# A change to a kernel

A Trainium2 kernel in Tile. Each change is traced through the code before it is run; then its result is given, and at the end why.

## The inputs

From the reference program:

~~~python
D_MODEL = 1024
BATCH = 1
SEQ = 2048
DEPTH = 2
N_MEM = 256
N_MIXERS = 2
N_A = (DEPTH + 1) // 2
N_B = DEPTH // 2
MIX_WIDTH = D_MODEL
MEM_HEADS = 4
MEM_HEAD_DIM = MIX_WIDTH // 4 // MEM_HEADS
MEM_WIDTH = MEM_HEADS * MEM_HEAD_DIM
MIXER_WIDTH = MIX_WIDTH - MEM_WIDTH
GLA_HEADS = 4
GLA_DV = MIXER_WIDTH // GLA_HEADS
GLA_DK = GLA_DV // 2
GLA_HK = GLA_HEADS * GLA_DK
GLA_GATE_RANK = 16
GLA_GATE_TAU = 16.0
GLA_CHUNK = 64
GLA_IN = 2 * GLA_HK + MIXER_WIDTH + GLA_GATE_RANK + MEM_WIDTH + MIX_WIDTH
DIL_GROUPS = ((128, 1), (512, 4), (2048, 16))
DIL_HEADS = 6
DIL_HEAD_DIM = MIXER_WIDTH // DIL_HEADS
DIL_IN = len(DIL_GROUPS) * 3 * MIXER_WIDTH + MEM_WIDTH + MIX_WIDTH
ROPE_THETA = 500000.0
ROPE_DIM = DIL_HEAD_DIM // 4
NORM_EPS = 1e-6
kernel_name = "hybrid_gla_dilated_memxattn"
_drawn_inputs = setup_inputs
def setup_inputs(seed: int = 0) -> dict:
    key = jax.random.key(seed)
    ks = jax.random.split(key, 16)
    f32 = jnp.float32
    nrm = lambda k, shape, scale: jax.random.normal(k, shape, f32) * scale
    return {
        "x": nrm(ks[0], (BATCH, SEQ, D_MODEL), 1.0),
        "mem": nrm(ks[1], (BATCH, N_MEM, D_MODEL), 1.0),
        "mem_norm_w": 1.0 + nrm(ks[2], (D_MODEL,), 0.02),
        "norm_w": 1.0 + nrm(ks[3], (DEPTH, D_MODEL), 0.02),
        "w_memkv": nrm(ks[4], (DEPTH, D_MODEL, 2 * MEM_WIDTH), D_MODEL ** -0.5),
        "w_out": nrm(ks[5], (DEPTH, MIX_WIDTH, D_MODEL), MIX_WIDTH ** -0.5),
        "w_in_a": nrm(ks[6], (N_A, D_MODEL, GLA_IN), D_MODEL ** -0.5),
        "w_gate_up": nrm(ks[7], (N_A, GLA_GATE_RANK, GLA_HK), GLA_GATE_RANK ** -0.5),
        "b_gate": nrm(ks[8], (N_A, GLA_HK), 0.1),
        "gla_norm_w": 1.0 + nrm(ks[9], (N_A, GLA_DV), 0.02),
        "w_in_b": nrm(ks[10], (N_B, D_MODEL, DIL_IN), D_MODEL ** -0.5),
        "final_norm_w": 1.0 + nrm(ks[11], (D_MODEL,), 0.02),
    }
def setup_inputs(seed=0):
    import zlib
    import numpy as np
    out = dict(_drawn_inputs(seed))
    spreads = {}
    factors = {'mem_norm_w': 8.0,
     'norm_w': 3.057,
     'b_gate': 2.872,
     'gla_norm_w': 5.984,
     'final_norm_w': 2.829}
    for name, (base, spread) in spreads.items():
        noise = np.random.default_rng([zlib.crc32(name.encode()), seed]).standard_normal(out[name].shape)
        drawn = base * np.exp(spread * noise) if base else spread * noise
        out[name] = __import__('jax').numpy.asarray(drawn.astype(out[name].dtype))
    for name, factor in factors.items():
        out[name] = (out[name] * factor).astype(out[name].dtype)
    return out
~~~

## The kernel

This version passes the check below. Parts that the changes do not touch are left out, as marked.

~~~python
import math
from contextlib import ExitStack
import concourse.bass as bass
import concourse.tile as tile
from concourse import mybir
F32 = mybir.dt.float32
F32R = mybir.dt.float32r
F16 = mybir.dt.float16
BF16 = mybir.dt.bfloat16
I32 = mybir.dt.int32
AF = mybir.ActivationFunctionType
ALU = mybir.AluOpType
AX = mybir.AxisListType
P = 128
T = 2048
D = 1024
KT = 8
NB = 16
EPS = 1e-6
HA = 4
DK = 96
DV = 192
NMEM = 256
SQ = 2.0 ** -16
SP = 2.0 ** 14
# ... lines 26 to 31 stand in the diff
    nc = tc.nc
    PE, V, A, G, SY = nc.tensor, nc.vector, nc.scalar, nc.gpsimd, nc.sync
    uid = [0]
    def tl(pool, shape, dt, tag):
        uid[0] += 1
        return pool.tile(shape, dt, name=f"{tag}_{uid[0]}", tag=tag)
    def pool(name, bufs=1, side="left", space=None):
        kw = {"space": space} if space is not None else {"side": side}
        return tc.tile_pool(name=name, bufs=bufs, **kw)
    PS = bass.MemoryType.PSUM
    ps_mm = ctx.enter_context(pool("ps_mm", 2, space=PS))
    ps_tr = ctx.enter_context(pool("ps_tr", 2, space=PS))
# ... lines 44 to 48 left out
    sp = ctx.enter_context(pool("small", 4))
# ... lines 50 to 58 left out
    id16 = tl(cp, [P, P], F16, "id16")
# ... lines 60 to 64 left out
    def col(n=1):
        ncol[0] += n
        return cols[:, ncol[0] - n:ncol[0]]
    eps = col()
    G.memset(eps, EPS)
    tiny = col()
    G.memset(tiny, 2.0 ** -40)
    lscale = col()
    G.memset(lscale, math.log(2.0 ** 13))
    one1 = col()
# ... lines 75 to 77 left out
    def pow2(dst_s, dst_inv, src, lo, target):
        e = tl(sp, [P, 1], F32, "p2e")
        V.tensor_scalar(out=e, in0=src, scalar1=lo, scalar2=None, op0=ALU.max)
        V.tensor_scalar(out=e.bitcast(I32), in0=e.bitcast(I32), scalar1=0x7F800000,
                        scalar2=None, op0=ALU.bitwise_and)
        V.tensor_scalar(out=dst_inv, in0=e, scalar1=1.0 / target, scalar2=None, op0=ALU.mult)
        V.reciprocal(dst_s, dst_inv)
    def colsum(src):
        t = bank(ps_tr)
        PE.matmul(t[:, 0:1], ones, src, start=True, stop=True)
        return t[:, 0:1]
    def norm_scale(raw, junk, cps, dve_sq=False):
        rm = tl(sp, [P, 2], F32, "rm")
        for i in range(2):
            hv = raw[:, 4 * i:4 * i + 4, :]
            if dve_sq and i == 1:
                V.tensor_tensor_reduce(out=junk[i], in0=hv, in1=hv, scale=1.0, scalar=0.0, op0=ALU.mult,
                                       op1=ALU.add, accum_out=rm[:, i:i + 1])
            else:
                A.activation(out=junk[i], in_=hv, func=AF.Square, accum_out=rm[:, i:i + 1])
        rb = tl(sp, [P, 1], BF16, "rb")
        V.tensor_tensor(out=rb, in0=rm[:, 0:1], in1=rm[:, 1:2], op=ALU.add)
        tot = bank(cps)[:, 0:1]
        PE.matmul(tot, ones, rb, start=True, stop=True)
        s = tl(sp, [P, 1], F32, "ws")
        A.activation(out=s, in_=tot, func=AF.Ln, bias=tiny)
        A.activation(out=s, in_=s, func=AF.Exp, scale=-0.5, bias=lscale)
        V.tensor_scalar(out=s.bitcast(I32), in0=s.bitcast(I32), scalar1=0x7F800000, scalar2=None,
                        op0=ALU.bitwise_and)
        inv = col()
        V.reciprocal(inv, s)
        return s, inv
    def load_w(wt, srcs, n, invh, staging, tag, cps, dve_sq=False):
        raw = tl(staging, [P, KT, n], F32, tag)
# ... lines 112 to 116 left out
        s, inv = norm_scale(raw, [wt[:, 1, 4 * i:4 * i + 4, :].bitcast(BF16) for i in range(2)], cps, dve_sq)
# ... lines 118 to 130 left out
        A.activation(out=t, in_=ss, func=AF.Ln, scale=1.0 / dim, bias=eps)
        A.activation(out=t, in_=t, func=AF.Exp, scale=-0.5)
# ... lines 133 to 136 left out
        A.activation(out=j, in_=x, func=AF.Square, accum_out=ss)
# ... lines 138 to 145 left out
    def split_P(src, n, hl, pt):
        fl = hl.rearrange("p a n -> p (a n)")
        hi, lo = fl[:, :n], fl[:, n:2 * n]
        A.activation(out=hi, in_=src, func=AF.Copy)
# ... lines 150 to 154 left out
        PE.matmul(o, sh, mh, start=first, stop=False)
        PE.matmul(o, sh, ml, start=False, stop=False)
        PE.matmul(o, sl, mh, start=False, stop=last)
# ... lines 158 to 161 left out
    def mem_kv(i, memT, spools):
# ... lines 163 to 168 left out
        for j, w in ((0, wk), (1, wv)):
# ... lines 170 to 175 left out
            rm = tl(sp, [P, 1], BF16, "rb")
            V.tensor_reduce(out=rm, in_=t, axis=AX.X, op=ALU.max, apply_absolute_value=True)
            tot = colsum(rm)
            s = tl(sp, [P, 1], F32, "ws")
            inv = col()
# ... lines 181 to 187 left out
    def load_mem(i, pl, invs, iq, flip=False):
# ... lines 189 to 197 left out
        sc = col()
        V.tensor_scalar(out=sc, in0=iq, scalar1=invs[0], scalar2=0.125 / SQ, op0=ALU.mult, op1=ALU.mult)
# ... lines 200 to 205 left out
        A.activation(out=q2[:, :, 0, :], in_=tv, func=AF.Copy, scale=SQ)
        V.scalar_tensor_tensor(out=q2[:, :, 1, :], in0=tv, scalar=SQ, in1=q2[:, :, 0, :], op0=ALU.mult,
                               op1=ALU.subtract)
# ... lines 209 to 216 left out
    def mem_scores(mem, qmT, wk, tg, hls):
        kk, kl, vm, sc, nsc, ov = mem
# ... lines 219 to 221 left out
        for hh in range(2):
# ... lines 223 to 236 left out
            hl = tl(hls[hh][0], [P, 2, 512], F16, hls[hh][1]) if isinstance(hls[hh], tuple) else hls[hh]
            ps.append(split_P(p_, 512, hl, p_.bitcast(F16).rearrange("p (a n) -> p a n", n=P)))
        return ps, den
    def mem_pv(mem, sd, om, po):
        kk, kl, vm, sc, nsc, ov = mem
# ... lines 242 to 244 left out
        for hh in range(2):
            pth, ptl = ps[hh]
            for jj in range(2):
                j = hh * 2 + jj
                for m in range(2):
                    ts = slice((jj * 2 + m) * P, (jj * 2 + m + 1) * P)
# ... lines 251 to 256 left out
        V.tensor_scalar(out=den, in0=den, scalar1=ov, scalar2=None, op0=ALU.mult)
        A.activation(out=om, in_=o[:, 256:512], func=AF.Copy)
        V.tensor_tensor(out=om, in0=o[:, 0:256], in1=om, op=ALU.add)
        omv = om.rearrange("p (h d) -> p h d", h=4)
        V.tensor_tensor(out=omv, in0=omv, in1=den.unsqueeze(2).to_broadcast([P, 4, 64]), op=ALU.mult)
    def silu(ps, n, inv, neg, dst, wk, etag="e"):
# ... lines 263 to 268 left out
        A.activation(out=e[:, :n], in_=e[:, :n], func=AF.Exp)
        A.activation(out=e[:, :n], in_=e[:, :n], func=AF.Ln, bias=one1)
        A.activation(out=e[:, :n], in_=e[:, :n], func=AF.Exp, scale=-1.0)
# ... lines 272 to 276 left out
    def neg_of(inv):
        t = col()
        V.tensor_scalar(out=t, in0=inv, scalar1=-1.0, scalar2=None, op0=ALU.mult)
        return t
# ... lines 281 to 296 left out
    wp = pa_ctx.enter_context(pool("wpa", 5))
# ... lines 298 to 300 left out
    def norm_w_scaled(i, p_, apply=True):
# ... lines 302 to 304 left out
        V.tensor_reduce(out=m, in_=nwb, axis=AX.X, op=ALU.max, apply_absolute_value=True)
        s = tl(sp, [P, 1], F32, "ws")
        inv = col()
# ... lines 308 to 312 left out
        V.tensor_scalar(out=nwb, in0=nwb, scalar1=s, scalar2=None, op0=ALU.mult)
        return nwb, inv
    with ExitStack() as c1:
# ... lines 316 to 329 left out
        def ga(b):
# ... lines 331 to 336 left out
            def emit(k0, k1_, t):
                hi = hT[:, 0, k0:k1_, :].rearrange("p k n -> p (k n)")
# ... lines 339 to 358 left out
        for r0 in (0, 32, 64):
# ... lines 360 to 365 left out
        V.tensor_reduce(out=bmix, in_=gnw, axis=AX.X, op=ALU.max, apply_absolute_value=True)
        wgu = tl(k0, [96, 384], F32R, "wgu")
        A.activation(out=wgu, in_=wraw, func=AF.Copy)
        V.tensor_tensor(out=wgu[64:96, :], in0=wraw[64:96, :], in1=wgu[64:96, :].bitcast(F32),
                        op=ALU.subtract)
# ... lines 371 to 461 left out
        def gla1(b, r):
# ... lines 463 to 465 left out
            def heads(t):
# ... lines 467 to 486 left out
        def gla2(b, r, aq, S):
# ... lines 488 to 505 left out
            for h in range(HA):
                A.activation(out=oj, in_=ob[h // 2][:, (h % 2) * DV:(h % 2 + 1) * DV], func=AF.Square,
                             accum_out=ss[:, h:h + 1])
            r4 = rstd_of(ss, 4, DV)
            og = tl(k1, [P, 768], F32, "og")
# ... lines 511 to 558 left out
    h2T = tl(h2p, [P, 2, KT, T], F16, "h2T")
    with ExitStack() as c2:
# ... lines 561 to 565 left out
        gneg = [neg_of(i) for _, i in w2[1:]]
        mem0 = load_mem(0, ca, kvi[0], iqm)
        V.tensor_scalar(out=bmix, in0=bmix, scalar1=14.0, scalar2=None, op0=ALU.mult)
        bv = tl(sp, [P, 1], F32, "rm")
        V.tensor_scalar(out=bv, in0=kvi[0][1], scalar1=2.0 ** 14, scalar2=None, op0=ALU.mult)
        V.tensor_tensor(out=bmix, in0=bv, in1=bmix, op=ALU.max)
        mhs = ((stg, "stg"), (sga, "stg"))
        def a2_q(b):
            hT = tl(k1, [P, 2, KT, P], F16, "hT")
            SY.dma_start(hT, hT_d[b])
            pq = bank(ps_mm)
            proj(pq[:, :256], hT, wqm, 0, 256)
            qm = split_qm(pq[:, :256], k2)
# ... lines 579 to 581 left out
        def a2_gate(hT):
            sg = tl(k1, [P, D], F32, "sg")
            for gh in range(2):
                pg = bank(ps_mm)
                for j in range(2):
                    proj(pg[:, j * 256:(j + 1) * 256], hT, w2[1 + gh * 2 + j][0], 0, 256)
                silu(pg, 512, [w2[1 + gh * 2 + j][1] for j in range(2)],
                     gneg[gh * 2:gh * 2 + 2], sg[:, gh * 512:(gh + 1) * 512], k2)
            gm = tl(sp, [P, 1], F32, "gm")
            V.tensor_reduce(out=gm, in_=sg, axis=AX.X, op=ALU.max, apply_absolute_value=True)
            V.tensor_tensor(out=gm, in0=gm, in1=bmix, op=ALU.mult)
            st = tl(sp, [P, 1], F32, "stok")
            it = tl(sp, [P, 1], F32, "itok")
            pow2(st, it, gm, 2.0 ** -40, 2.0 ** 14)
            return sg, st, it
        def a2_branch(b, om, sg, st):
            og = tl(k2, [P, 768], F32, "og")
            SY.dma_start(og, og_d[b])
            V.scalar_tensor_tensor(out=sg[:, 0:768], in0=og, scalar=st, in1=sg[:, 0:768], op0=ALU.mult,
                                   op1=ALU.mult)
            V.scalar_tensor_tensor(out=sg[:, 768:1024], in0=om, scalar=st, in1=sg[:, 768:1024], op0=ALU.mult,
                                   op1=ALU.mult)
            bT = tl(k2, [P, 2, KT, P], F16, "bT")
            def emit(k0, k1_, t):
                hi = bT[:, 0, k0:k1_, :].rearrange("p k n -> p (k n)")
                A.activation(out=hi, in_=t, func=AF.Copy)
                V.tensor_tensor(out=bT[:, 1, k0:k1_, :].rearrange("p k n -> p (k n)"), in0=t, in1=hi,
                                op=ALU.subtract)
            split_T(sg, KT, emit)
            return bT
        def a2_out(b, bT, it):
            cj = tl(sp, [P, 4], F32, "cj")
            V.tensor_scalar(out=cj, in0=iwo, scalar1=it, scalar2=None, op0=ALU.mult)
            xt = tl(k1, [P, D], F32, "x")
            SY.dma_start(xt, x[b * P:(b + 1) * P, :])
            for gh in range(2):
                po = bank((ps_o, ps_x)[gh])
                for j in range(2):
                    jj = gh * 2 + j
                    proj(po[:, j * 256:(j + 1) * 256], bT, wo[jj][0], 0, 256)
                    V.scalar_tensor_tensor(out=xt[:, jj * 256:(jj + 1) * 256], in0=po[:, j * 256:(j + 1) * 256],
                                           scalar=cj[:, jj:jj + 1], in1=xt[:, jj * 256:(jj + 1) * 256],
                                           op0=ALU.mult, op1=ALU.add)
            SY.dma_start(x1_d[b * P:(b + 1) * P, :], xt)
            return xt
        def a2_h2(b, xt):
# ... lines 628 to 639 stand in the diff
                    SY.dma_start(a21_d[:, hl, :, x * P:(x + 1) * P], h2T[:, hl, 0:4, b * P:(b + 1) * P])
        def a2_sums(i):
            b = i // 4 * 8 + i % 4
            (h11, l11), (h12, l12), (h21, l21), (h22, l22) = (
                [h2T[:, hl, 4 * k:4 * k + 4, d * P:(d + 1) * P] for hl in range(2)] for d in (b, b + 4) for k in (0, 1))
            x, s = (ag[:, y].rearrange("p a n -> p (a n)").bitcast(F32).rearrange("p (k n) -> p k n", k=4)
                    for y in (1, 2))
            def split(t, name, o, eng):
                o = o.rearrange("p a (k n) -> p a k n", k=4)
                A.activation(out=o[:, 0], in_=t, func=AF.Copy)
                eng.tensor_tensor(out=o[:, 1], in0=t, in1=o[:, 0], op=ALU.subtract)
                SY.dma_start(s_d[name][:, i], o)
# ... lines 652 to 658 stand in the diff
            split(x, "S3", os_[1], V)
            V.tensor_tensor(out=s, in0=s, in1=h11, op=ALU.subtract)
            V.tensor_tensor(out=s, in0=s, in1=l11, op=ALU.subtract)
            split(s, "S2", os_[2], V)
            V.tensor_tensor(out=s, in0=h12, in1=s, op=ALU.subtract)
            V.tensor_tensor(out=s, in0=s, in1=l12, op=ALU.add)
            split(s, "S4", ag[:, 3], V)
        hT, om = a2_q(0)
        for j in range(4):
            wt = tl(wo_p, [P, 2, KT, 256], F16, f"wo{j}")
            wo.append((wt, load_w(wt, [(0, a["w_out"][0, :, j * 256:(j + 1) * 256])], 256, None,
                                  (stg, sga)[j % 2], "stg", ps_tr)))
        iwo = col(4)
        for j in range(4):
            V.tensor_copy(iwo[:, j:j + 1], wo[j][1])
        as_ = tl(stg, [P, 4, 2, 512], F16, "stg")
        ag = tl(sga, [P, 4, 2, 512], F16, "stg")
        mhs = (as_[:, 0], ag[:, 0])
        gt = a2_gate(hT)
        xt = None
        for b in range(NB):
            bT = a2_branch(b, om, gt[0], gt[1])
            it = gt[2]
            if b + 1 < NB:
                hT, om = a2_q(b + 1)
                gt = a2_gate(hT)
            xo = a2_out(b, bT, it)
            if b > 0:
                a2_h2(b - 1, xt)
                if b in SUMS_AT:
                    a2_sums(SUMS_AT.index(b))
            xt = xo
        a2_h2(NB - 1, xt)
# ... lines 692 to 696 left out
    def perm(t, g):
        return t if g == 0 else t.rearrange("p (l f) -> p f l", f=GROUPS[g][0])
    def fold(t, g):
        return t if g == 0 else t.rearrange("p (f l) -> p f l", f=GROUPS[g][0])
    def gdst(t, g, c):
        if g == 0:
            return t[:, c * 512:(c + 1) * 512]
        f = GROUPS[g][0]
        n = 512 // f
        return t.rearrange("p (f l) -> p f l", f=f)[:, :, c * n:(c + 1) * n]
    c3 = ctx.enter_context(ExitStack())
    wp = c3.enter_context(pool("wpb", 6))
    fsc = {}
    def wbase(u):
        return u[1] * 2304 + u[0] * 256
    def pair_raw(c0s, now=True):
        d = dict(raw=tl(stg, [P, KT, 256], F32, "stg"), w=[], m=len(c0s), c0=c0s)
        if now:
            for j in range(d["m"]):
                pair_load(d, j)
        return d
    def pair_load(d, j):
# ... lines 719 to 743 stand in the diff
        V.reciprocal(inv, s)
# ... lines 745 to 754 stand in the diff
        for k in range(KT):
            mm3(t, w[:, 0, k], w[:, 1, k], h2T[:, 0, k, cs], h2T[:, 1, k, cs], k == 0, k == KT - 1)
        return t
    heads = [((h // 2, g), h % 2) for h in range(6) for g in (2, 1, 0)]
    GATE2 = [7680, 7680 + P]
    def head_cols(n):
        if n == len(heads):
            return GATE2[1:]
        u, i = heads[n]
        return [wbase(u) + i * P, wbase(u) + 768 + i * P]
    with ExitStack() as cv:
        cv.enter_context(tc.manual_schedule(engines={mybir.EngineType.PE}))
# ... lines 767 to 772 left out
        H = T // 2
        Ss = {n: tl(svp, [P, 8, 2, 4, P], F16, n) for n in ("S1", "S2", "S4")}
        def c2(shape=(512,)):
            return tl(c2p, [P, *shape], F32, "c2")
        def quad(i, k, hl, x, n=1):
            t0 = x // 4 * 1024 + i * 512 + x % 4 * P
            return h2T[:, hl, 4 * k:4 * k + 4, t0:t0 + n * P]
        def f32q(i, k, x, eng):
            t = c2((4, P))
            eng.tensor_tensor(out=t, in0=quad(i, k, 0, x), in1=quad(i, k, 1, x), op=ALU.add)
            return t
        def split(t, hi, lo, eng):
            A.activation(out=hi, in_=t, func=AF.Copy)
            eng.tensor_tensor(out=lo, in0=t, in1=hi, op=ALU.subtract)
        def sums(x):
            x21 = f32q(1, 0, x, G)
            s = f32q(1, 1, x, V)
            V.tensor_tensor(out=s, in0=s, in1=x21, op=ALU.add)
            split(s, Ss["S1"][:, x, 0], Ss["S1"][:, x, 1], V)
            x11 = f32q(0, 0, x, G)
            V.tensor_tensor(out=s, in0=s, in1=x11, op=ALU.subtract)
            split(s, Ss["S2"][:, x, 0], Ss["S2"][:, x, 1], V)
            x12 = f32q(0, 1, x, V)
            V.tensor_tensor(out=s, in0=x12, in1=s, op=ALU.subtract)
            split(s, Ss["S4"][:, x, 0], Ss["S4"][:, x, 1], V)
            G.tensor_tensor(out=x21, in0=x11, in1=x21, op=ALU.subtract)
            split(x21, quad(1, 0, 0, x), quad(1, 0, 1, x), G)
        def load_s(xs):
            for n, t in Ss.items():
                SY.dma_start(t[:, xs], s_d[n][:, xs])
        def load_s3(x):
            for hl in range(2):
                SY.dma_start(quad(1, 0, hl, x), s_d["S3"][:, x, hl])
        COMBOS = ("B11", "T2", "T1", "T3", "B21", "T4", "B22")
        def set_raw(c0):
            raw = tl(stg, [P, KT, 256], F32, "stg")
            v = w_in_b[:, c0:c0 + 256].rearrange("(k p) n -> p k n", p=P)
            for k0 in (0, 4):
                SY.dma_start(raw[:, k0:k0 + 4, :], v[:, k0:k0 + 4, :])
            src = {f"B{r + 1}{q + 1}": raw[:, 4 * r:4 * r + 4, q * P:(q + 1) * P] for r in range(2) for q in range(2)}
            return dict(raw=raw, src=src, w={}, at=0)
        def set_norm(d, cps):
            d["t"] = tl(wp, [P, 2, 2, 4, P], F16, "w")
            j = d["t"][:, 0].rearrange("p a k n -> p (a k n)").bitcast(BF16).rearrange("p (k n) -> p k n", k=4)
            d["s"], d["inv"] = norm_scale(d["raw"], [j, j], cps)
            V.tensor_tensor(out=d["inv"], in0=d["inv"], in1=invh1, op=ALU.mult)
# ... lines 819 to 870 left out
        def out_v(u, h, c, t):
            g = u[1]
            vh = tl(vv_, [P, 2, 512], F16, "vh")
            hi, lo = fold(vh[:, 0], g), fold(vh[:, 1], g)
# ... lines 875 to 878 left out
            dst = v_d[u[0], g, h]
# ... lines 880 to 919 left out
        def mem_out(c):
            for pr in range(2):
                sg = msg[c][pr]
# ... lines 923 to 931 left out
        def gate4(c):
            t = proj_t(wg4["w"][0], c)
            e, sg = c2(), c2()
# ... lines 935 to 938 left out
            V.scalar_tensor_tensor(out=sg, in0=t, scalar=wg4["inv"][0], in1=e, op0=ALU.mult, op1=ALU.mult)
# ... lines 940 to 979 left out
        after = None
        for n, (kind, key, c0) in enumerate(sets):
            if kind == "v":
                fsc[key] = col()
                V.tensor_scalar(out=fsc[key], in0=cur["inv"], scalar1=1.0 / SQ, scalar2=None, op0=ALU.mult)
            end = n + 1 == len(sets)
            for cc in range(2):
                p_ = n * 2 + cc - 1
                def side(i):
                    if cc == 0 and i == 5:
                        (pair_norm if end else set_norm)(nxt, ps_tr)
                    if not end:
                        if cc == 0 and i in (5, 6):
                            set_diff(nxt, ("T1", "T2")[i - 5])
                        if cc == 1:
# ... lines 995 to 1000 left out
                            if i == 4:
                                nx[0] = set_raw(sets[n + 2][2]) if n + 2 < len(sets) else pair_raw(head_cols(0))
                    elif cc == 1 and i < 2:
                        pair_split(nxt, i)
                    if end and cc == 1 and i == 1:
                        nx[0] = pair_raw(head_cols(1))
                    if i == 4:
                        if 0 <= p_ - 1 < NB:
# ... lines 1009 to 1011 left out
                    if i == 5 and 0 <= p_ < NB:
                        mem_a(p_)
                        mem_q(p_ + 1)
                    if i == 1 and 1 < p_ < NB + 2 and p_ % 4 == 1:
# ... lines 1016 to 1022 left out
                sblock(cur["w"], cc, cur["inv"] if kind == "g" else SQ, side, done)
                if end:
                    for hl in range(2):
                        SY.dma_start(h2T[:, hl, 0:4, H * cc + 512:H * cc + 1024],
                                     a21_d[:, hl, :, cc * 512:(cc + 1) * 512])
            cur, nxt = nxt, nx[0]
    c4 = c3.enter_context(ExitStack())
    c4.enter_context(tc.manual_schedule(engines={mybir.EngineType.PE}))
# ... lines 1031 to 1034 left out
    rope = [tl(cb, [P, T // 2], F32, f"rope{x}") for x in range(2)]
    for x in range(2):
        for q in range(2):
            for y in range(2):
                SY.dma_start(rope[x][64 * q + 32 * y:64 * q + 32 * y + 32, :], a["rope"][64 * q + 32 * x:64 * q + 32 * x + 32, :])
    gk = c4.enter_context(pool("gk", 1))
    pk = c4.enter_context(pool("pk", 4))
    vp = c4.enter_context(pool("vp", 2))
    bk = c4.enter_context(pool("bk", 1))
    qp = c4.enter_context(pool("qp", 2))
    def load_v(n, x):
        u, i = heads[n]
# ... lines 1047 to 1078 stand in the diff
        sc, nsc = hd["sc"], hd["nsc"]
        js = [step * 2, step * 2 + 1]
        ns = hd["ns"]
        if js[0] % ns == 0:
            hd["st"][js[0] // ns] = tl(sp, [P, 2 * ns], F32, f"st{ns}")
        st = hd["st"][js[0] // ns]
        jc = js[0] % ns
        s = bank(ps_g)
        mx = tl(sp, [P, 2], F32, "mx")
        pm = tl(pk, [P, 512], F32, "pm")
        ws = []
        at = 0
        slots = []
        for jj, j in enumerate(js):
            w = 2 if j % nb > 0 else 1
            ws.append(w)
            o = s[:, at:at + w * P]
            qs = slice(j * P, (j + 1) * P)
            ks = slice((j + 1 - w) * P, (j + 1) * P)
            mm3(o, q[:, 0, qs], q[:, 1, qs], k_[:, 0, ks], k_[:, 1, ks], True, True)
            slots += [(jj, hf, at // P + hf) for hf in range(w)]
            at += w * P
        at = 0
        for jj, w in enumerate(ws):
            V.tensor_tensor_reduce(out=pm[:, at:at + w * P], in0=s[:, at:at + w * P],
                                   in1=masks["mw" if w == 2 else "mf"], scale=1.0,
# ... lines 1105 to 1110 stand in the diff
            at += ws[jj] * P
            A.activation(out=p_, in_=p_, func=AF.Exp, scale=sc, bias=st[:, jc + jj:jc + jj + 1],
                         accum_out=st[:, ns + jc + jj:ns + jc + jj + 1])
        pth, ptl = split_P(pm[:, :at], at, tl(pk, [P, 2, 512], F16, "ph"), tl(pk, [P, 8, P], F16, "pt"))
        runs = []
        for jj, hf, sl in slots:
            kb = js[jj] - ws[jj] + 1 + hf
            if ws == [2, 2] and sl == 2:
                runs[-1][2] += 1
            else:
                runs.append([kb, sl, 1, js[jj] % 4])
        if len(runs) == 3 and ws == [2, 2]:
            runs = [runs[0], runs[2], runs[1]]
        hd["pv"][step] = (pth, ptl, runs)
    def att_pv(hd, step):
        u, vt = hd["u"], hd["v"]
        pth, ptl, runs = hd["pv"].pop(step)
        j2 = step % 2
        if j2 == 0:
            hd["ob"] = bank((ps_o, ps_tr)[step // 2 % 2])
        ob = hd["ob"]
# ... lines 1132 to 1136 left out
        if j2 == 1:
            j4 = step // 2
            osb = tl(*((bk, [P, 512], F32, "rw") if hd["ns"] < 16 and j4 % 2 else (gk, [P, 512], F32, "osb")))
            V.tensor_copy(osb, ob)
            if hd["ns"] == 16:
                SY.dma_start(o_d[hd["h"]][u[1]][:, j4 * 512:(j4 + 1) * 512], osb)
            else:
                hd["osb"][j4] = osb
    def att_stats(hd, x):
        u, h, ns = hd["u"], hd["h"], hd["ns"]
        g = u[1]
        nph, nb = GROUPS[g]
# ... lines 1149 to 1154 stand in the diff
            rows = stT[s_ * ns:(s_ + 1) * ns, :].rearrange("p (r l) -> p r l", r=n)
            dv = st_d[h][s_, g, :].rearrange("(r f b l) -> f b r l", r=n, f=nph, b=nb)
            if g == 0:
                SY.dma_start(dv[0][x * ns:(x + 1) * ns], rows)
            elif g == 1:
                for p_ in range(nph):
                    SY.dma_start(dv[p_], rows[p_ * 4:(p_ + 1) * 4])
            else:
                SY.dma_start(st_d[h][s_, g, :].rearrange("(q l) -> q l", q=16), stT[s_ * 16:(s_ + 1) * 16, :])
    def prep_load(h, c=None):
        n = P if c is None else 32
        l0 = 0 if c is None else 32 * c
        nm = tl(gk, [16, 3, P], F32, "nm")[:, :, 0:n]
        dn = tl(gk, [16, 3, P], F32, "dn")[:, :, 0:n]
        for s_, t in ((0, nm), (1, dn)):
            SY.dma_start(t, st_d[h][s_].rearrange("g (q l) -> q g l", q=16)[:, :, l0:l0 + n])
        return h, c, n, nm, dn
    def prep_mix(d):
        h, c, n, nm, dn = d
        mn = tl(gk, [16, P], F32, "mn")[:, 0:n]
        V.tensor_tensor(out=mn, in0=nm[:, 0, :], in1=nm[:, 1, :], op=ALU.min)
        V.tensor_tensor(out=mn, in0=mn, in1=nm[:, 2, :], op=ALU.min)
# ... lines 1177 to 1182 stand in the diff
        V.reciprocal(mn, mn)
        for g in range(3):
            V.scalar_tensor_tensor(out=nm[:, g, :], in0=nm[:, g, :], scalar=fsc[h // 2, g][0:16, :], in1=mn,
                                   op0=ALU.mult, op1=ALU.mult)
        fv = f_d[h].rearrange("c g (q l) -> g q c l", q=16)
        for g in range(3):
            if c is None:
                SY.dma_start(fv[g], nm[:, g, :].rearrange("q (c l) -> q c l", c=4))
            else:
                SY.dma_start(fv[g][:, c], nm[:, g, :])
    def item_og(h, c, osb=None):
        cs = slice(c * 512, (c + 1) * 512)
        sg = tl(bk, [P, 512], F32, "sg")
        SY.dma_start(sg, sg_d[h][:, cs])
        og = tl(gk, [P, 3, 512], F32, "og")
        if h < 5:
            SY.dma_start(og[:, 0, :], o_d[h][0][:, cs])
        SY.dma_start(og[:, 1, :].rearrange("p (f l) -> p f l", f=4), gdst(o_d[h][1], 1, c))
        SY.dma_start(og[:, 2, :].rearrange("p (f l) -> p f l", f=16), gdst(o_d[h][2], 2, c))
        return h, c, sg, og
    def item_fb(h, c):
        fb = tl(gk, [P, 3, 16, 32], F32, "fb")
        src = f_d[h][c, 0, :]
# ... lines 1206 to 1212 stand in the diff
                        in1=fb[:, 2], op=ALU.mult)
        V.tensor_tensor(out=fb[:, 0], in0=o0.rearrange("p (l q) -> p q l", q=16),
                        in1=fb[:, 0], op=ALU.mult)
# ... lines 1216 to 1222 stand in the diff
        V.tensor_tensor(out=sv, in0=acc, in1=sv, op=ALU.mult)
        if osb is None:
            SY.dma_start(br_d[c][:, :, h, :], sg.rearrange("p (n t) -> p n t", n=4))
        return sg
    NH = len(heads)
    NS = 8 * NH
    hds, live = {}, {}
    wcur, wnext = cur, nxt
    def gate_silu(t, c):
# ... lines 1232 to 1292 stand in the diff
        return t
    def wo_split(raw, hi, lo):
        A.activation(out=hi, in_=raw, func=AF.Copy)
        V.tensor_tensor(out=lo, in0=raw, in1=hi.bitcast(F32), op=ALU.subtract)
    last = hds[NH - 1]
    wg5 = wcur
    gneg5 = neg_of(wg5["inv"][0])
    gt = {}
    def gate_half(x):
        c, hf = divmod(x, 2)
# ... lines 1303 to 1306 left out
        for k in range(4 * hf, 4 * hf + 4):
            mm3(gt[c], w[:, 0, k], w[:, 1, k], h2T[:, 0, k, cs], h2T[:, 1, k, cs], k == 0, k == KT - 1)
        if hf == 1:
            gate_silu(gt.pop(c), c)
    def load_br(p_):
        for k0, k1 in ((0, 5), (6, 8)):
            o = 0 if k0 == 0 else 5
            SY.dma_start(brs[p_ % 2][:, o:o + k1 - k0], br_d[p_ // 4][:, p_ % 4, k0:k1])
    raws = {0: wo_raw(0, tl(stg, [P, KT, 256], F32, "stg"))}
    wo0 = [tl(wp, WSH, F32R, "w") for _ in range(4)]
    its, fbs, pre, b5s = {}, {}, {}, {}
    for x in range(14):
        if x < 10:
# ... lines 1320 to 1325 stand in the diff
            f_main(fs[1], P1)
        for y in ((0, 1), (2, 3), (4,), (5,), (6,), (7,))[x] if x < 6 else ():
# ... lines 1328 to 1334 stand in the diff
            for y in range(2):
                load_br(y)
        if 0 <= c < 4:
            if not odd:
# ... lines 1339 to 1349 stand in the diff
            kh = x - 1
            wo_split(raws[0][:, 4 * kh:4 * kh + 4], wo0[kh], wo0[2 + kh])
        if x == 2:
            raws[1] = wo_raw(1, tl(stg, [P, KT, 256], F32, "stg"))
            wo1 = [tl(qp, [P, KT, 256], F32R, nm) for nm in ("q", "k")]
        if x in (4, 5):
            ks = slice(4 * (x - 4), 4 * (x - 3))
            wo_split(raws[1][:, ks], wo1[0][:, ks], wo1[1][:, ks])
        if x == 4:
            raws[2] = wo_raw(2, tl(vp, [P, KT, 256], F32, "v"))
        if x == 6:
            raws[3] = wo_raw(3, tl(stg, [P, KT, 256], F32, "stg"))
        if x == 5:
# ... lines 1363 to 1365 left out
            wo2 = [tl(f0, [P, KT, 512], F32R, nm) for nm in ("wh2", "wl2")]
            x1v = x1_d.rearrange("(b p) d -> b p d", p=P)
            ov = out.rearrange("(b p) d -> b p d", p=P)
            fw = tl(wp, [P, D], F32, "w")
            SY.dma_start(fw, bcast_row(a["final_norm_w"], D))
            bhls = [tl(f0, [P, 2, KT - 1, P], F32R, f"bhl{y}") for y in range(2)]
            def load_b(p_, br=True):
                if br:
                    load_br(p_)
                xt = tl(fp, [P, D], F32, "x")
                SY.dma_start(xt, x1v[p_])
                wo_split(brs[p_ % 2], bhls[p_ % 3][:, 0], bhls[p_ % 3][:, 1])
                return dict(p=p_, x=xt, b=bhls[p_ % 3], ss=tl(sp, [P, 4], F32, "ss4"), n=0, t={},
                            e=tl(pk, [P, D], BF16, "pm"))
# ... lines 1380 to 1385 left out
            def f_main(d, parts, t=None):
# ... lines 1387 to 1389 left out
                for c0, n in parts:
                    for k in range(KT - 1):
# ... lines 1392 to 1394 left out
            def f_fin(d, parts):
                t = d["t"].pop(parts[0])
                lo_, hi_ = parts[0][0], parts[-1][0] + parts[-1][1]
                b5 = b5s[d["p"] // 4]
                ts = slice(d["p"] % 4 * P, (d["p"] % 4 + 1) * P)
                for c0, n in parts:
                    mm3(t[:, c0 - lo_:c0 - lo_ + n], b5[:, 0, ts], b5[:, 1, ts], wcol(5, 0, c0, n), wcol(5, 1, c0, n),
                        False, c0 + n == hi_)
                cs = slice(lo_, hi_)
                V.tensor_tensor(out=d["x"][:, cs], in0=t[:, :hi_ - lo_], in1=d["x"][:, cs], op=ALU.add)
                A.activation(out=d["e"][:, cs], in_=d["x"][:, cs], func=AF.Square,
                             accum_out=d["ss"][:, d["n"]:d["n"] + 1])
# ... lines 1407 to 1410 left out
            def f_end(p_, d, w):
                tot = tl(sp, [P, 1], F32, "ss")
                V.tensor_reduce(out=tot, in_=d["ss"][:, :d["n"]], axis=AX.X, op=ALU.add)
                r = rstd_of(tot, 1, D)
                xt = d["x"]
                for c0 in range(0, D, w):
# ... lines 1417 to 1451 left out
def _constants():
# ... lines 1453 to 1463 left out
    inv = f(500000.0) ** (-np.arange(half, dtype=f) / f(half))
# ... lines 1465 to 1496 left out
~~~

## The check

Each version is built for the chip and then run in the instruction-level simulator with its race detector on. The run must end, and the outputs must be finite and agree with the reference within bounds. A version can fail by a data race, a semaphore race, a deadlock, NaN or inf, wrong values, a read of memory that it has not written, or a refusal by the build. The simulator fills memory that was never written with NaN and refuses most reads of bytes that still belong to an earlier tile. Tile gives a tile its slot at its first write; tiles of one tag take their slots in the order in which the code first writes them, while other ready work may be reordered; a deadlock over slots is found when the kernel is built.

## Change 1, to the kernel above

~~~diff
--- before.py
+++ after.py
@@ -26,6 +26,7 @@
 LSP = math.log(SP)
 NEG = -3.0e38
 GROUPS = ((1, 16), (4, 4), (16, 1))
+MANUAL = ("PE", "DVE", "Activation", "Pool")
 SUMS_AT = (6, 8, 10, 12, 13, 14)
 SWAP = [(i + 16) % 32 for i in range(32)]
 def trunk(ctx, tc, a, out):
@@ -628,12 +629,21 @@
             r = rstd_of(rowss(xt, k2), 1, D)
             xn = tl(k1, [P, D], F32, "sg")
             V.scalar_tensor_tensor(out=xn, in0=xt, scalar=r, in1=nw1, op0=ALU.mult, op1=ALU.mult)
+            if 0 < b < NB - 2:
+                hl = as_[:, 2:4].rearrange("p a b n -> p (a b n)")
+                A.activation(out=hl[:, 0:D], in_=xn, func=AF.Copy)
+                V.tensor_tensor(out=hl[:, D:2 * D], in0=xn, in1=hl[:, 0:D], op=ALU.subtract)
+                SY.dma_start_transpose(h2T[:, :, :, b * P:(b + 1) * P].rearrange("p a k n -> p (a k) n"), hl)
+                a2_save(b)
+                return
             def emit(k0, k1_, t):
                 tv = t.rearrange("p (k n) -> p k n", n=P)
                 hi = h2T[:, 0, k0:k1_, b * P:(b + 1) * P]
                 A.activation(out=hi, in_=tv, func=AF.Copy)
                 V.tensor_tensor(out=h2T[:, 1, k0:k1_, b * P:(b + 1) * P], in0=tv, in1=hi, op=ALU.subtract)
             split_T(xn, KT, emit)
+            a2_save(b)
+        def a2_save(b):
             if b % 8 >= 4:
                 x = b // 8 * 4 + b % 4
                 for hl in range(2):
@@ -652,7 +662,7 @@
             G.tensor_tensor(out=x, in0=h21, in1=l21, op=ALU.add)
             V.tensor_tensor(out=s, in0=h22, in1=l22, op=ALU.add)
             V.tensor_tensor(out=s, in0=s, in1=x, op=ALU.add)
-            os_ = [ag[:, 3]] * 3 if i + 1 == len(SUMS_AT) else [as_[:, y] for y in (1, 2, 3)]
+            os_ = [ag[:, 3]] * 3 if i + 1 == len(SUMS_AT) else [as_[:, 1], ag[:, 3], as_[:, 1]]
             split(s, "S1", os_[0], V)
             G.tensor_tensor(out=x, in0=h11, in1=x, op=ALU.subtract)
             G.tensor_tensor(out=x, in0=x, in1=l11, op=ALU.add)
@@ -719,25 +729,26 @@
         v = w_in_b[:, d["c0"][j]:d["c0"][j] + P].rearrange("(k p) n -> p k n", p=P)
         for k0 in (0, 4):
             SY.dma_start(d["raw"][:, k0:k0 + 4, j * P:(j + 1) * P], v[:, k0:k0 + 4, :])
-    def pair_norm(d, cps, common=False):
-        raw = d["raw"]
-        m = d["m"]
-        d["w"] = [tl(wp, [P, 2, KT, P], F16, "w") for _ in range(m)]
-        rm = tl(sp, [P, 2], F32, "rm")
-        for j in range(m):
-            A.activation(out=d["w"][j][:, 1].bitcast(BF16), in_=raw[:, :, j * P:(j + 1) * P], func=AF.Square,
-                         accum_out=rm[:, j:j + 1])
-        n = 1 if common else m
+    def pair_sq(d):
+        d["w"] = [tl(wp, [P, 2, KT, P], F16, "w") for _ in range(d["m"])]
+        d["rm"] = tl(sp, [P, 2], F32, "rm")
+        for j in range(d["m"]):
+            A.activation(out=d["w"][j][:, 1].bitcast(BF16), in_=d["raw"][:, :, j * P:(j + 1) * P], func=AF.Square,
+                         accum_out=d["rm"][:, j:j + 1])
+    def pair_sum(d, cps, common=False):
+        n = d["n"] = 1 if common else d["m"]
         rb = tl(sp, [P, n], BF16, f"rb{n}")
         if common:
-            V.tensor_tensor(out=rb, in0=rm[:, 0:1], in1=rm[:, 1:2], op=ALU.add)
+            V.tensor_tensor(out=rb, in0=d["rm"][:, 0:1], in1=d["rm"][:, 1:2], op=ALU.add)
         else:
-            V.tensor_copy(rb, rm[:, 0:n])
+            V.tensor_copy(rb, d["rm"][:, 0:n])
         tot = bank(cps)[:, 0:n]
         PE.matmul(tot, ones, rb, start=True, stop=True)
-        s = tl(sp, [P, n], F32, f"ws{n}")
-        A.activation(out=s, in_=tot, func=AF.Ln, bias=tiny)
-        A.activation(out=s, in_=s, func=AF.Exp, scale=-0.5, bias=lscale)
+        d["sc"] = tl(sp, [P, n], F32, f"ws{n}")
+        A.activation(out=d["sc"], in_=tot, func=AF.Ln, bias=tiny)
+        A.activation(out=d["sc"], in_=d["sc"], func=AF.Exp, scale=-0.5, bias=lscale)
+    def pair_scale(d):
+        n, m, s = d["n"], d["m"], d["sc"]
         V.tensor_scalar(out=s.bitcast(I32), in0=s.bitcast(I32), scalar1=0x7F800000, scalar2=None,
                         op0=ALU.bitwise_and)
         inv = col(n)
@@ -745,10 +756,19 @@
         V.tensor_scalar(out=inv, in0=inv, scalar1=invh1, scalar2=None, op0=ALU.mult)
         d["s"] = [s[:, j * (n - 1):j * (n - 1) + 1] for j in range(m)]
         d["inv"] = [inv[:, j * (n - 1):j * (n - 1) + 1] for j in range(m)]
+    def pair_norm(d, cps, common=False):
+        pair_sq(d)
+        pair_sum(d, cps, common)
+        pair_scale(d)
+    def pair_hi(d, j):
+        A.activation(out=d["w"][j][:, 0], in_=d["raw"][:, :, j * P:(j + 1) * P], func=AF.Copy, scale=d["s"][j])
+    def pair_lo(d, j):
+        w = d["w"][j]
+        V.scalar_tensor_tensor(out=w[:, 1], in0=d["raw"][:, :, j * P:(j + 1) * P], scalar=d["s"][j], in1=w[:, 0],
+                               op0=ALU.mult, op1=ALU.subtract)
     def pair_split(d, j):
-        w, r = d["w"][j], d["raw"][:, :, j * P:(j + 1) * P]
-        A.activation(out=w[:, 0], in_=r, func=AF.Copy, scale=d["s"][j])
-        V.scalar_tensor_tensor(out=w[:, 1], in0=r, scalar=d["s"][j], in1=w[:, 0], op0=ALU.mult, op1=ALU.subtract)
+        pair_hi(d, j)
+        pair_lo(d, j)
     def proj_t(w, c):
         t = mm_bank()
         cs = slice(c * 512, (c + 1) * 512)
@@ -1047,32 +1067,33 @@
         if x == 0:
             hds[n]["v"] = tl(vp, [P, 4, 2, 4, P], F16, "v")
         SY.dma_start(hds[n]["v"][:, x], v_d[u[0], u[1], i][:, x])
-    def evac(ts, c, g, dsts, X):
-        r0 = 64 * (c // 2)
-        for j in range(2):
-            A.activation(out=X[r0 + 32 * j:r0 + 32 * j + 32, :], in_=ts[j][0:32, :], func=AF.Copy)
-        for j in range(2):
-            hi = gdst(dsts[j][:, 0, :], g, c)
-            A.activation(out=hi, in_=perm(ts[j], g), func=AF.Copy, scale=SQ)
-            V.scalar_tensor_tensor(out=gdst(dsts[j][:, 1, :], g, c), in0=perm(ts[j], g), scalar=SQ, in1=hi,
-                                   op0=ALU.mult, op1=ALU.subtract)
-    def rope_quad(c, g, dsts, X):
+    def evac(t, j, c, g, dst, X):
+        r0 = 64 * (c // 2) + 32 * j
+        A.activation(out=X[r0:r0 + 32, :], in_=t[0:32, :], func=AF.Copy)
+        hi = gdst(dst[:, 0, :], g, c)
+        A.activation(out=hi, in_=perm(t, g), func=AF.Copy, scale=SQ)
+        V.scalar_tensor_tensor(out=gdst(dst[:, 1, :], g, c), in0=perm(t, g), scalar=SQ, in1=hi, op0=ALU.mult,
+                               op1=ALU.subtract)
+    def rope_a(c, X):
         cs = slice(c * 512, (c + 1) * 512)
         W = tl(bk, [P, 512], F32, "rw")
         V.stream_shuffle(W, X, SWAP)
         G.tensor_tensor(out=W, in0=W, in1=rope[1][:, cs], op=ALU.mult)
         V.tensor_tensor(out=X, in0=X, in1=rope[0][:, cs], op=ALU.mult)
+        return W
+    def rope_b(g, X, W):
         V.tensor_tensor(out=W, in0=X, in1=W, op=ALU.add)
+        A.activation(out=fold(X.bitcast(F16)[:, 0:512], g), in_=perm(W, g), func=AF.Copy, scale=SQ)
+    def rope_c(c, g, dsts, X, W):
         hl = X.bitcast(F16).rearrange("p (a n) -> p a n", a=2)
         hi, lo = fold(hl[:, 0], g), fold(hl[:, 1], g)
-        A.activation(out=hi, in_=perm(W, g), func=AF.Copy, scale=SQ)
         V.scalar_tensor_tensor(out=lo, in0=perm(W, g), scalar=SQ, in1=hi, op0=ALU.mult, op1=ALU.subtract)
         for y in range(2):
             for j in range(2):
                 r0 = 64 * y + 32 * j
                 for x in range(2):
                     V.tensor_copy(gdst(dsts[j][0:32, x, :], g, c + 2 * y), fold(hl[r0:r0 + 32, x], g))
-    def att_scores(hd, step):
+    def att_scores(hd, step, mid=None):
         u = hd["u"]
         nph, nb = GROUPS[u[1]]
         q, k_ = hd["qk"]
@@ -1105,6 +1126,8 @@
                                    scalar=NEG, op0=ALU.add, op1=ALU.max, accum_out=mx[:, jj:jj + 1])
             at += w * P
         V.tensor_scalar(out=st[:, jc:jc + 2], in0=mx, scalar1=nsc, scalar2=LSP, op0=ALU.mult, op1=ALU.add)
+        if mid:
+            mid()
         at = 0
         for jj, j in enumerate(js):
             p_ = pm[:, at:at + ws[jj] * P]
@@ -1149,6 +1172,11 @@
         t = bank(ps_tr)
         PE.transpose(t[:2 * ns, :P], hd["st"][x], ident)
         stT = tl(gk, [32, P], F32, "stT")[0:2 * ns, :]
+        return hd, x, t, stT
+    def stats_out(hd, x, t, stT):
+        u, h, ns = hd["u"], hd["h"], hd["ns"]
+        g = u[1]
+        nph, nb = GROUPS[g]
         n = 16 // nph
         V.tensor_copy(stT.rearrange("p (r l) -> p r l", r=n), t[:2 * ns, :P].rearrange("p (l r) -> p r l", r=n))
         for s_ in range(2):
@@ -1177,6 +1205,8 @@
         for g in range(3):
             V.tensor_tensor(out=nm[:, g, :], in0=mn, in1=nm[:, g, :], op=ALU.subtract)
         A.activation(out=nm, in_=nm, func=AF.Exp)
+        return h, c, n, nm, dn, mn
+    def prep_out(h, c, n, nm, dn, mn):
         V.tensor_tensor(out=dn, in0=dn, in1=nm, op=ALU.mult)
         V.tensor_tensor(out=mn, in0=dn[:, 0, :], in1=dn[:, 1, :], op=ALU.add)
         V.tensor_tensor(out=mn, in0=mn, in1=dn[:, 2, :], op=ALU.add)
@@ -1206,7 +1236,7 @@
         SY.dma_start(fb.rearrange("p g q l -> p (g q l)"),
                      bass.AP(tensor=src.tensor, offset=src.offset, ap=[[0, P], [1, 1536]]))
         return fb
-    def item_mix(it, fb, osb=None):
+    def item_mul(it, fb, osb=None):
         h, c, sg, og = it
         o0 = og[:, 0, :] if osb is None else osb
         G.tensor_tensor(out=fb[:, 2], in0=og[:, 2, :].rearrange("p (q l) -> p q l", q=16),
@@ -1216,7 +1246,10 @@
         f1v = fb[:, 1].rearrange("p (r f) l -> p r f l", f=4)
         G.tensor_tensor(out=f1v, in0=og[:, 1, :].rearrange("p (f l r) -> p r f l", f=4, r=4),
                         in1=f1v, op=ALU.mult)
+    def item_sum(it, fb, osb=None):
+        h, c, sg, og = it
         acc = fb[:, 0]
+        f1v = fb[:, 1].rearrange("p (r f) l -> p r f l", f=4)
         V.tensor_tensor(out=acc, in0=acc, in1=fb[:, 2], op=ALU.add)
         V.tensor_tensor(out=acc, in0=acc, in1=fb[:, 1], op=ALU.add)
         sv = sg.rearrange("p (l q) -> p q l", q=16)
@@ -1232,61 +1265,102 @@
         sg = tl(bk, [P, 512], F32, "sg2")
         silu(t, 512, [wg5["inv"][0]], [gneg5], sg, bk, "rx")
         SY.dma_start(sg_d[5][:, c * 512:(c + 1) * 512], sg)
-    def scores(at):
-        att_scores(hds[at // 8], at % 8)
+    def scores(at, mid=None):
+        att_scores(hds[at // 8], at % 8, mid)
     def pv(at):
         att_pv(hds[at // 8], at % 8)
-        if at % 8 == 7 and at // 8 % 3 < 2:
-            att_stats(hds.pop(at // 8), 0)
+    todo = {}
+    def later(s, f, *a_):
+        todo.setdefault(s, []).append(lambda: f(*a_))
     preps, items = {}, {}
-    for s in range(NS):
-        n, e = divmod(s, 8)
-        if s >= 10:
-            scores(s - 10)
-        if s >= 13:
-            pv(s - 13)
-        u, i = heads[n]
-        if e == 0:
-            d = wcur
-            sc = col()
-            V.tensor_scalar(out=sc, in0=d["inv"][0], scalar1=d["inv"][1],
-                            scalar2=(128.0 ** -0.5) / (SQ * SQ), op0=ALU.mult, op1=ALU.mult)
-            hds[n] = dict(u=u, h=u[0] * 2 + i, sc=sc, nsc=neg_of(sc), pv={}, st={}, osb={},
-                          ns=16 if n + 1 < NH else 4, qk=[tl(qp, [P, 2, T], F16, nm) for nm in ("q", "k")])
-            if n > 0:
-                wnext = pair_raw(head_cols(n + 1), False)
-        if n > 0 and e < wnext["m"]:
-            pair_load(wnext, e)
-        c = (0, 2, 1, 3)[e // 2]
-        live[e % 2] = proj_t(d["w"][e % 2], c)
-        if e % 4 == 0:
-            rx = tl(bk, [P, 512], F32, "rx")
-        if e % 2 == 1:
-            evac([live[0], live[1]], c, u[1], hds[n]["qk"], rx)
+    def mixes(s):
+        h, x = divmod(s - 35, 24)
+        if not 0 <= h < 5:
+            if s < NS:
+                return
+            h, x = 4, s - 131
+        step = 4 if h < 4 else 3
+        if x == 0:
+            later(s + 1, stats_out, *att_stats(hds[3 * h + 2], 0))
+        if x == 1:
+            preps[h] = prep_load(h)
+        if x == 2:
+            preps[h] = prep_mix(preps[h])
+        if x == 3:
+            prep_out(*preps.pop(h))
+        if h == 4:
+            x += 1
+        for y in range(4):
+            if x == 7 + step * y:
+                item_mul(*items[y])
+            if x == 8 + step * y:
+                item_sum(*items.pop(y))
+        for y in range(4):
+            if x == 8 + step * (y - 1):
+                items[y] = (item_og(h, y), item_fb(h, y))
+    with ExitStack() as c5:
+        c5.enter_context(tc.manual_schedule(engines={getattr(mybir.EngineType, e_) for e_ in MANUAL}))
+        chunk = None
+        for s in range(NS):
+            n, e = divmod(s, 8)
+            def mid():
+                if chunk:
+                    evac(*chunk)
+            if s >= 10:
+                scores(s - 10, mid)
+            else:
+                mid()
+            if s % 4 == 0 and s > 0:
+                pn, pc = (s - 1) // 8, (s // 4 - 1) % 2
+                pg, pq = heads[pn][0][1], hds[pn]["qk"]
+                W = rope_a(pc, rx)
+            if s >= 13:
+                pv(s - 13)
+            if s % 4 == 0 and s > 0:
+                rope_b(pg, rx, W)
+            if s >= 13 and (s - 13) % 8 == 7 and (s - 13) // 8 % 3 < 2:
+                later(s, stats_out, *att_stats(hds.pop((s - 13) // 8), 0))
+            u, i = heads[n]
+            if e == 0:
+                d = wcur
+                sc = col()
+                V.tensor_scalar(out=sc, in0=d["inv"][0], scalar1=d["inv"][1],
+                                scalar2=(128.0 ** -0.5) / (SQ * SQ), op0=ALU.mult, op1=ALU.mult)
+                hds[n] = dict(u=u, h=u[0] * 2 + i, sc=sc, nsc=neg_of(sc), pv={}, st={}, osb={},
+                              ns=16 if n + 1 < NH else 4, qk=[tl(qp, [P, 2, T], F16, nm) for nm in ("q", "k")])
+                if n > 0:
+                    wnext = pair_raw(head_cols(n + 1), False)
+            if e == 3:
+                pair_sum(wnext, ps_tr)
+            c = (0, 2, 1, 3)[e // 2]
+            t = proj_t(d["w"][e % 2], c)
+            if s % 4 == 0 and s > 0:
+                rope_c(pc, pg, pq, rx, W)
+            if e % 4 == 0:
+                rx = tl(bk, [P, 512], F32, "rx")
+            chunk = (t, e % 2, c, u[1], hds[n]["qk"][e % 2], rx)
+            for f in todo.pop(s, []):
+                f()
+            m = wnext["m"]
+            if n > 0 and e < m:
+                pair_load(wnext, e)
+            if e == 2:
+                pair_sq(wnext)
+            if e == 3:
+                later(s + 1, pair_scale, wnext)
+                later(s + 1, pair_hi, wnext, 0)
+                later(s + 2, pair_lo, wnext, 0)
+                if m > 1:
+                    later(s + 2, pair_hi, wnext, 1)
+                    later(s + 3, pair_lo, wnext, 1)
+            if e > 3:
+                load_v(n, e - 4)
+            mixes(s)
             wcur = wnext
-        if e % 4 == 3:
-            rope_quad(c % 2, u[1], hds[n]["qk"], rx)
-        if e == 2:
-            pair_norm(wcur, ps_tr)
-        elif 4 <= e < 4 + wcur["m"]:
-            pair_split(wcur, e - 4)
-        if e > 3:
-            load_v(n, e - 4)
-        h, x = divmod(s - 35, 24)
-        if 0 <= h < 5:
-            step = 4 if h < 4 else 2
-            if x == 0:
-                att_stats(hds[3 * h + 2], 0)
-                preps[h] = prep_load(h)
-            if x == 1:
-                prep_mix(preps.pop(h))
-            at = [[y for y in range(4) if x == o + step * y] for o in ((4, 5, 7) if h < 4 else (3, 3, 5))]
-            for y in at[2]:
-                item_mix(*items.pop(y))
-            for y in at[0]:
-                items[y] = [item_og(h, y)]
-            for y in at[1]:
-                items[y].append(item_fb(h, y))
+        evac(*chunk)
+        W = rope_a(1, rx)
+        rope_b(0, rx, W)
+        rope_c(1, 0, hds[NH - 1]["qk"], rx, W)
     WSH = [P, 4, 256]
     def wo_raw(j, t):
         SY.dma_start(t, a["w_out"][1, :, j * 256:(j + 1) * 256].rearrange("(k p) n -> p k n", p=P))
@@ -1320,6 +1394,12 @@
             scores(NS - 10 + x)
         if x < 13:
             pv(NS - 13 + x)
+        if x == 4:
+            stats_out(*att_stats(hds.pop(NH - 2), 0))
+        if x < 4:
+            for f in todo.pop(NS + x, []):
+                f()
+            mixes(NS + x)
         if x == 7:
             f_main(fs[0], P1)
         if x == 9:
@@ -1328,7 +1408,7 @@
             gate_half(y)
         c, odd = divmod(x - 3, 2)
         if 0 <= c < 4 and not odd:
-            att_stats(last, c)
+            stats_out(*att_stats(last, c))
         c, odd = divmod(x - 4, 2)
         if x == 1:
             brs = [t[:, 0:(KT - 1) * P].rearrange("p (k n) -> p k n", k=KT - 1) for t in rope]
@@ -1339,11 +1419,13 @@
                 pre[c] = prep_load(5, c)
                 its[c] = item_og(5, c)
             else:
-                prep_mix(pre.pop(c))
+                prep_out(*prep_mix(pre.pop(c)))
                 fbs[c] = item_fb(5, c)
         c, odd = divmod(x - 6, 2)
         if 0 <= c < 4 and not odd:
-            sg = item_mix(its.pop(c), fbs.pop(c), last["osb"].pop(c))
+            it = its.pop(c), fbs.pop(c), last["osb"].pop(c)
+            item_mul(*it)
+            sg = item_sum(*it)
             b5s[c] = tl(vp, [P, 2, 512], F32R, "v")
             wo_split(sg, b5s[c][:, 0], b5s[c][:, 1])
         if x in (1, 2):
~~~

### Trace

**Step 1. The hunks.**
- `MANUAL` names four engines for a manual schedule.
- `a2_h2` gains a DMA-transpose path for blocks 1 to 13. It touches `as_[:, 2:4]` and `h2T`; the save moves into `a2_save`.
- `a2_sums` output buffers become `as_[:, 1]`, `ag[:, 3]`, `as_[:, 1]`.
- `pair_norm` and `pair_split` are cut into pieces. They touch tags `w`, `rm`, `rb*`, `ws*` and a `ps_tr` bank.
- `evac` becomes per projection; `rope_quad` becomes `rope_a/b/c` on `rx` and `rw`.
- `att_scores` takes `mid`; `att_stats` splits off `stats_out`, so its `ps_tr` bank lives longer.
- `prep_mix` splits off `prep_out`; `item_mix` becomes `item_mul` and `item_sum`.
- The main loop is rewritten with `todo`, `mixes` and a nested manual schedule. The tail takes over head 16's statistics and the end of item 4.

**Step 2. The transpose path.** `as_` is `[P, 4, 2, 512]` F16, so `as_[:, 2:4]` flattens to 2048 columns: hi in 0:1024, lo in 1024:2048. The destination `"p a k n -> p (a k) n"` has strides 8T for a and T for k, so they merge into 16 blocks. Column block j = a*8+k goes to block j, which is the layout the old `emit` wrote. The dtype is 2-byte, the partition count is 128, the destination is SBUF at b*256 bytes, and the issuer is SY. The Trainium skill's DMA page allows exactly this on the hardware-generated queues. Whether the builder takes a strided block destination is not visible in print; no printed rule refuses it.

**Step 3. Buffer sharing.** Does `hl` collide with the sums or the memory path? `mhs` uses index 0 of `as_` and `ag`; `x, s` use `ag` 1 and 2. The `os_` line leaves only `as_` 1 and `ag` 3, so 2:4 is private to the new path. S1 and S2 share `as_[:, 1]`, and S3 and S4 share `ag[:, 3]`, except in the last sum, where all four share `ag[:, 3]`. Each reuse is a write after a DMA read of one tile, which Tile orders. The same tracking covers rewriting `hl` for b+1 while the previous transpose reads it.

**Step 4. Sums read after h2.** At loop b=6, h2 blocks 0 to 5 exist and sum 0 needs 0 and 4. At b=13, sum 4 needs 8 and 12, and `a2_h2(12)` has just been emitted. At b=14, sum 5 needs 9 and 13, and 13 was just emitted. `a2_save` is defined before any call, and the early `return` calls it first. Any transpose on a second stream is serialised by Tile.

**Step 5. The pair pieces.** `pair_load` runs at e=0,1, `pair_sq` at e=2, `pair_sum` at e=3. `todo` runs `pair_scale` and `pair_hi 0` at e=4, `pair_lo 0` and `pair_hi 1` at e=5, `pair_lo 1` at e=6. The next head reads `d["w"]` at e=0. For n=0, `wnext` is the preloaded pair. For n=17, `head_cols(18)` gives m=1 and the last piece lands at s=141, below NS=144. `wcur = wnext` now runs every step, but `d` was bound at e=0, so head n keeps its weights. Tag `w` needs 4 of 6 slots. Names `n`, `rm`, `sc`, `s`, `inv` are each set before use, also through `pair_norm`.

**Step 6. Delayed evac.** A projection at s is evacuated by `mid` at s+1. At s=0 `chunk` is None. At s=4, `mid` evacuates (j=1, c=2), then `rope_a` gets pc=(1-1)%2=0. At s=8, pc=1 and pn=0. These match c%2 of the old calls, and `rx` is replaced only after `rope_c`. `rope_b` writes hi into `X`'s first half after the add has read `X`; `rope_c` then fills lo. After the loop, the last chunk (s=143, c=3) and pc=1, g=0 are handled explicitly.

**Step 7. Could the q/k slots deadlock under fixed order?** `qp` has two slots. Head n's q is first written at s=8n+1 in `mid`. Head n-2's last scores are at 8(n-2)+7+10 = 8n+1, the same step. Inside `att_scores` every `mm3` stands before `if mid:`, so the release precedes the write in program order. Head n's scores start at 8n+10, after `rope_c` at 8n+8. `v` is likewise loaded at e=4 after `pv` of head n-2's step 7 at s=8n+4. `ph`/`pt` have four slots for scores leading pv by three steps, unchanged.

**Step 8. `ps_tr`, two banks.** `pv` step = (s-13)%8 opens a `ps_tr` bank at e=3 (step 6) and closes it at e=4 (step 7); also e=7 to e=0. At e=3 `pair_sum` takes the other bank, read by the Ln in that step. At s=35, `mixes` adds `att_stats(hds[2])`, which takes that bank after the Ln and holds it to `todo[36]`. At s=36 nothing else opens one: 23//8%3 is 2. At other e=4 steps the transpose follows the closing copy and `stats_out` runs in the same step. No holder waits on a later opener. The body of `mm_bank` is left out, but only one projection is live at once, fewer than before.

**Step 9. Statistics at s=35.** `pv` is at 22, yet head 2's last scores (23) ran at s=33, so `st` is whole. `stats_out` runs in `todo[36]` ahead of `prep_load` in `mixes(36)`. `prep_out` at 38 writes `f_d`; `item_fb` reads it at 39. Head 2's last output at s=36 precedes `item_og` at 39.

**Step 10. Items.** Loads fall at x=4,8,12,16, `item_mul` at 7,11,15,19, `item_sum` at 8,12,16,20. At x=8 the sum is emitted before the next load, so single `sg/og/fb` slots suffice. `item_sum` rebuilds `f1v` and takes `acc` itself. Under h=4 the shift gives loads at 4,7,10,13 and sums at 7,10,13,16, that is up to s=147, tail x=3.

**Step 11. Tail.** `mixes(144..147)` keeps h=4 by the divmod. `item_og(5, 0)` comes at x=4, after the final sum. `load_br(0/1)` at x=1 needs `br_d[0]`, written at s=138. Head 16's pv ends at 135, x=4, where `stats_out(*att_stats(hds.pop(NH - 2), 0))` precedes `prep_load(5, 0)`. Head 15 finishes at s=140 in the loop. No `todo` entry is stranded.

**Step 12. Fixed order in general.** With every dependency and slot release running forward in program order, order-keeping on four engines closes no cycle. How nested manual schedules that both hold PE behave is not printed.

**Step 13. Forecast.** No fault was found. The riskiest new access is the write of head n's q at s=8n+1, closed by `mid()` standing after the `mm3` calls. Remaining doubt lies in the strided transpose destination and the nested manual schedule. The forecast is a pass.

Verdict before the run: it passes the check (chance of passing: 82 in 100).

### Result

The version passed the check.

## Why change 1 passed

A near version produced NaN or inf:

~~~text
NonfiniteError: brd3_107_195 has 16384 nan elements, 20%
~~~

From that version to this one:

~~~diff
--- before.py
+++ after.py
@@ -1397,5 +1397,5 @@
         if x == 4:
             stats_out(*att_stats(hds.pop(NH - 2), 0))
-        if x < 3:
+        if x < 4:
             for f in todo.pop(NS + x, []):
                 f()
~~~

The easiest place to break was the end of head 4's mixing, which now runs past the loop. For `h == 4`, `step` is 3 and `x` is raised by one, so `item_sum` runs at shifted 8, 11, 14 and 17. The last, y=3, is s = 131 + 16 = 147, after the loop (NS = 144), at tail x=3. The old loop used step 2 and mixed y=3 at s = 131 + 11 = 142, inside the loop.

`if x < 4:` with `mixes(NS + x)` reaches 147. The near version's `if x < 3:` stops at 146: `item_mul` for y=3 runs, but its `item_sum`, and with it the store to `br_d[c][:, :, h, :]` for c=3, h=4, never does. `load_br` for blocks 12 to 15 still reads heads 0 to 4. One such read holds 128 × 5 × 128 = 81920 elements, and the missing head is 128 × 128 = 16384, exactly 20%. The message's `brd3` and both counts fit; that the named access is this `load_br` read is likely, since the message prints no instruction.

The deciding rule comes from the code (every head that `load_br` reads must have been stored) and from the check's filling of unwritten memory with NaN.

The trace in hindsight. Steps 10 and 11 decided it: they ran the shifted schedule to "s=147, tail x=3" and "`mixes(144..147)`", the one trip the near version loses. 

Step 8 rested on the left-out `mm_bank`, and steps 2 and 12 left the builder open. The pass shows that the build takes the strided transpose destination and the nested manual schedule, and that no slot deadlock arises; it settles nothing about the chip. Step 11 checked the readers of `br_d[0]` but named no reader of `br_d[3]`, whose last store is the late one.

To carry over. When a software-pipelined loop's step or offset grows so that its last items spill past the loop, compute the final trip of the last item and check that the tail's bound includes it, and that every DRAM block read later has had its store.
